# Winograd weight sums formed by accumulating DMA, more Winograd chunk pairs, and a shared tile ring for those sums and the final gain

A Trainium2 kernel in Tile, reviewed for correctness before it was run.

## The reference

~~~python
import math
import jax, jax.numpy as jnp
from jax import lax
import numpy as np
D_MODEL = 4096
BATCH = 1
SEQ = 256
DEPTH = 1
N_META = 16
ATTN_HEADS = 16
HEAD_DIM = 128
D_ATTN = ATTN_HEADS * HEAD_DIM
D_CONV = D_MODEL - D_ATTN
CONV_GROUPS = 16
CONV_WIDTH = 3
D_MIX = D_ATTN + D_CONV
D_IN = 4 * D_ATTN + 4 * D_CONV
Q_BLOCK = 128
EPS = 1e-6
kernel_name = "hymba_stickbreak_shortconv_hybrid"
def rmsnorm(x, g):
    xf = x.astype(jnp.float32)
    y = xf * lax.rsqrt(jnp.mean(xf * xf, axis=-1, keepdims=True) + EPS)
    return (y * g.astype(jnp.float32)).astype(x.dtype)
def group_rmsnorm(x, g, groups):
    shp = x.shape
    xf = x.astype(jnp.float32).reshape(shp[:-1] + (groups, shp[-1] // groups))
    y = xf * lax.rsqrt(jnp.mean(xf * xf, axis=-1, keepdims=True) + EPS)
    return (y.reshape(shp) * g.astype(jnp.float32)).astype(x.dtype)
def stick_breaking_attention(q, k, v):
    L = q.shape[2]
    scale = 1.0 / math.sqrt(HEAD_DIM)
    bounds = [(0, min(N_META, L))] + [(s, min(s + Q_BLOCK, L)) for s in range(N_META, L, Q_BLOCK)]
    outs = []
    for q0, q1 in bounds:
        qb = q[:, :, q0:q1].astype(jnp.float32)
        kb = k[:, :, :q1].astype(jnp.float32)
        vb = v[:, :, :q1].astype(jnp.float32)
        z = jnp.einsum('bhqd,bhkd->bhqk', qb, kb) * scale
        t_pos = jnp.arange(q0, q1)[:, None]
        s_pos = jnp.arange(q1)[None, :]
        mask = s_pos < t_pos
        log_beta = jax.nn.log_sigmoid(z)
        log_keep = jnp.where(mask, jax.nn.log_sigmoid(-z), 0.0)
        after = lax.cumsum(log_keep, axis=3, reverse=True) - log_keep
        a = jnp.where(mask, jnp.exp(log_beta + after), 0.0)
        outs.append(jnp.einsum('bhqk,bhkd->bhqd', a, vb))
    return jnp.concatenate(outs, axis=2).astype(v.dtype)
def short_conv(u, w):
    L = u.shape[1]
    up = jnp.pad(u, ((0, 0), (CONV_WIDTH - 1, 0), (0, 0)))
    y = up[:, 0:L] * w[0]
    for i in range(1, CONV_WIDTH):
        y = y + up[:, i:i + L] * w[i]
    return y
def hybrid_layer(x, norm_g, w_in, conv_w, attn_norm_g, conv_norm_g, w_out):
    B, L, _ = x.shape
    h = rmsnorm(x, norm_g)
    p = h @ w_in
    cuts = [D_ATTN, 2 * D_ATTN, 3 * D_ATTN, 4 * D_ATTN,
            4 * D_ATTN + D_CONV, 4 * D_ATTN + 2 * D_CONV, 4 * D_ATTN + 3 * D_CONV]
    q, k, v, g_attn, b_conv, c_conv, h_conv, z_conv = jnp.split(p, cuts, axis=-1)
    def heads(t):
        return t.reshape(B, L, ATTN_HEADS, HEAD_DIM).transpose(0, 2, 1, 3)
    o = stick_breaking_attention(heads(q), heads(k), heads(v))
    o = o.transpose(0, 2, 1, 3).reshape(B, L, D_ATTN)
    o = group_rmsnorm(o * jax.nn.silu(g_attn), attn_norm_g, ATTN_HEADS)
    y = b_conv * short_conv(c_conv * h_conv, conv_w)
    y = group_rmsnorm(y * jax.nn.silu(z_conv), conv_norm_g, CONV_GROUPS)
    return x + jnp.concatenate([o, y], axis=-1) @ w_out
def setup_inputs(seed: int = 0) -> dict:
    key = jax.random.key(seed)
    ks = jax.random.split(key, 10)
    f32 = jnp.float32
    x = jax.random.normal(ks[0], (BATCH, SEQ, D_MODEL), f32)
    meta_tokens = jax.random.normal(ks[1], (N_META, D_MODEL), f32)
    norm_g = 1.0 + 0.01 * jax.random.normal(ks[2], (DEPTH, D_MODEL), f32)
    w_in = jax.random.normal(ks[3], (DEPTH, D_MODEL, D_IN), f32) * (D_MODEL ** -0.5)
    conv_w = jax.random.normal(ks[4], (DEPTH, CONV_WIDTH, D_CONV), f32) * (CONV_WIDTH ** -0.5)
    attn_norm_g = 1.0 + 0.01 * jax.random.normal(ks[5], (DEPTH, D_ATTN), f32)
    conv_norm_g = 1.0 + 0.01 * jax.random.normal(ks[6], (DEPTH, D_CONV), f32)
    w_out = jax.random.normal(ks[7], (DEPTH, D_MIX, D_MODEL), f32) * (D_MIX ** -0.5)
    final_norm_g = 1.0 + 0.01 * jax.random.normal(ks[8], (D_MODEL,), f32)
    return {"x": x, "meta_tokens": meta_tokens, "norm_g": norm_g, "w_in": w_in,
            "conv_w": conv_w, "attn_norm_g": attn_norm_g, "conv_norm_g": conv_norm_g,
            "w_out": w_out, "final_norm_g": final_norm_g}
def reference(x, meta_tokens, norm_g, w_in, conv_w, attn_norm_g, conv_norm_g, w_out, final_norm_g):
    B = x.shape[0]
    meta = jnp.broadcast_to(meta_tokens.astype(x.dtype)[None], (B, N_META, D_MODEL))
    hs = jnp.concatenate([meta, x], axis=1)
    for l in range(DEPTH):
        hs = hybrid_layer(hs, norm_g[l], w_in[l], conv_w[l], attn_norm_g[l],
                          conv_norm_g[l], w_out[l])
    return rmsnorm(hs, final_norm_g)[:, N_META:]
_drawn_inputs = setup_inputs
def setup_inputs(seed=0):
    import zlib
    import numpy as np
    out = dict(_drawn_inputs(seed))
    spreads = {}
    factors = {'norm_g': 4.176, 'attn_norm_g': 8.0, 'conv_norm_g': 8.0, 'final_norm_g': 5.659}
    for name, (base, spread) in spreads.items():
        noise = np.random.default_rng([zlib.crc32(name.encode()), seed]).standard_normal(out[name].shape)
        drawn = base * np.exp(spread * noise) if base else spread * noise
        out[name] = __import__('jax').numpy.asarray(drawn.astype(out[name].dtype))
    for name, factor in factors.items():
        out[name] = (out[name] * factor).astype(out[name].dtype)
    return out
~~~

## The kernel before

This version passed the check below.

~~~python
import math
from contextlib import ExitStack
import concourse.bass as bass
import concourse.tile as tile
from concourse import mybir
from concourse._compat import with_exitstack
F32 = mybir.dt.float32
F32R = mybir.dt.float32r
I32 = mybir.dt.int32
AF = mybir.ActivationFunctionType
ALU = mybir.AluOpType
AX = mybir.AxisListType
P = 128
D = 4096
KC = D // P
SEQ = 256
META = 16
L = SEQ + META
XROW = 320
HEADS = 16
UNITS = 32
UNITS_PER = 16
GROUPS = 8
EPS = 1e-6
ZW = 416
NEG = -1.0e30
SEED = float(0x5F1FFFF9)
NA = 2.38924456
NB = 0.703952253
RS = -0.375 * NB
WARM = 10
LOADS, SPLITS, RING = 8, 5, 6
SJ = (4, 6, 8, 10, 12, 14)
G0, CW0, AG0, CG0, NPAR = 0, 32, 80, 96, 112
@with_exitstack
def kernel_body(ctx, tc, xt, xin, xm, par, fg, w1, w2, out):
    nc = tc.nc
    const = ctx.enter_context(tc.tile_pool(name="const", bufs=1))
    wk = ctx.enter_context(tc.tile_pool(name="wk", bufs=1))
    wp = ctx.enter_context(tc.tile_pool(name="wp", bufs=4))
    wp.tile([P, 8], F32, name="pad_w", bufs=1)
    pp = ctx.enter_context(tc.tile_pool(name="pp", bufs=1, space=bass.MemoryType.PSUM))
    dp = ctx.enter_context(tc.tile_pool(name="dp", bufs=1, space=bass.MemoryType.DRAM))
    turn = [0]
    hd = {}
    def bank(nm, i=None):
        if i is None:
            i = turn[0] % 8 if "w_out" in hd else 4 + turn[0] % 4
            turn[0] += 1
        return pp.tile([P, 512], F32, tag=f"b{i}", name=nm)
    ones = wk.tile([P, P], F32, tag="zl", name="ones")
    nc.vector.memset(ones, 1.0 / P)
    warm = bank("warm")
    for _ in range(WARM):
        nc.tensor.matmul(out=warm[:, :P], lhsT=ones, rhs=ones, start=True, stop=True)
    pt = const.tile([P, NPAR], F32, name="pt")
    nc.sync.dma_start(out=pt, in_=par)
    pieces = []
    ends = {}
    fin = {}
    ms = [("m", g) for g in range(GROUPS - 1)]
    for g in range(GROUPS):
        for j in range(KC // 2):
            pieces += [(q, g, j) for q in ("ABTU" if g and j in SJ else "AB")]
            if g == 0 and 4 <= j < 13:
                pieces.append(("x", j - 4))
        fin[g] = len(pieces) - 1
        for u, b in ((0, 0), (0, 1), (1, 0), (1, 1), (0, 2), (0, 3), (1, 2), (1, 3)):
            for kc in range(4):
                pieces.append(("p", (2 * g + u, b), kc))
            ends.setdefault(g, []).append(len(pieces) - 1)
            if g == GROUPS - 1 and b == 2 + u:
                pieces += ms[2 * u:2 * u + 2]
    n1 = len(pieces)
    for nb in range(9):
        for kc in range(16 if nb < 7 else 8):
            pieces.append(("o", nb, kc))
            if nb == 0 and kc in (5, 6, 8):
                pieces.append(ms[4 + (kc - 4) // 2])
    n = len(pieces)
    where, c1, c2 = {}, 0, 0
    for i, p in enumerate(pieces):
        if p[0] in "pAB":
            where[i] = w1[c1]
            c1 += 1
        elif p[0] == "o":
            where[i] = w2[c2]
            c2 += 1
    mixd = [dp.tile([P, 4, SEQ], F32, name=f"mixd{g}") for g in range(GROUPS - 1)]
    ident = const.tile([P, P], F32, name="ident")
    nc.vector.memset(ident, 0.0)
    nc.gpsimd.affine_select(out=ident, in_=ident, pattern=[[-1, P]], compare_op=ALU.not_equal, fill=1.0,
                            base=0, channel_multiplier=1)
    eight = const.tile([P, META], F32, name="eight")
    nc.vector.memset(eight, 1.0)
    nc.gpsimd.affine_select(out=eight, in_=eight, pattern=[[-8, META]], compare_op=ALU.is_ge, fill=0.0,
                            base=0, channel_multiplier=1)
    nc.gpsimd.affine_select(out=eight, in_=eight, pattern=[[8, META]], compare_op=ALU.is_ge, fill=0.0,
                            base=7, channel_multiplier=-1)
    at = const.tile([P, 4 * P], F32, name="at")
    nc.vector.memset(at[:, :P], 0.0)
    a3 = const.tile([META, P], F32, name="a3")
    nc.vector.memset(a3, 0.0)
    zmask = const.tile([P, L], F32, name="zmask")
    nc.vector.memset(zmask, 0.0)
    nc.gpsimd.affine_select(out=zmask[:, L - P:], in_=zmask[:, L - P:], pattern=[[-1, P]],
                            compare_op=ALU.is_gt, fill=NEG, base=0, channel_multiplier=1)
    one = const.tile([P, 1], F32, name="one")
    nc.vector.memset(one, 1.0)
    half = const.tile([P, 1], F32, name="half")
    nc.vector.memset(half, 0.5)
    rstd = const.tile([P, L], F32, name="rstd")
    rt = const.tile([P, 2], F32, name="rt")
    rq = const.tile([P, 2], F32, name="rq")
    rt2 = const.tile([P, 2], F32, name="rt2")
    fac = const.tile([P, 8], F32, name="fac")
    sq9 = const.tile([P, 9], F32, name="sq9")
    def rsqrt_raw(src, n, eps, x, y, t):
        v = nc.vector
        v.tensor_scalar(out=x, in0=src, scalar1=eps, scalar2=None, op0=ALU.add)
        v.tensor_scalar(out=y.bitcast(I32), in0=x.bitcast(I32), scalar1=-0.5, scalar2=SEED,
                        op0=ALU.mult, op1=ALU.add)
        v.tensor_tensor(out=t, in0=y, in1=y, op=ALU.mult)
        v.tensor_tensor(out=t, in0=t, in1=x, op=ALU.mult)
        v.scalar_tensor_tensor(out=y, in0=t, scalar=-NA, in1=y, op0=ALU.add, op1=ALU.mult)
        v.scalar_tensor_tensor(out=t, in0=y, scalar=NB * NB, in1=y, op0=ALU.mult, op1=ALU.mult)
        v.tensor_tensor(out=t, in0=t, in1=x, op=ALU.mult)
        v.scalar_tensor_tensor(out=t, in0=t, scalar=-10.0 / 3.0, in1=t, op0=ALU.add, op1=ALU.mult)
        v.scalar_tensor_tensor(out=y, in0=t, scalar=5.0, in1=y, op0=ALU.add, op1=ALU.mult)
        return y
    def small(nm):
        return [wk.tile([P, 4], F32, tag=f"sm{i}", name=f"{nm}{i}") for i in range(3)]
    xctx = ExitStack()
    xp = xctx.enter_context(tc.tile_pool(name="xp", bufs=1, side="right"))
    xs = [xp.tile([P, 4, 2, XROW], F32R, name=f"xs{j}") for j in range(8)]
    xp.tile([P, 40], F32, name="pad_x")
    sctx = ExitStack()
    sp = sctx.enter_context(tc.tile_pool(name="sp", bufs=1))
    S = {j: sp.tile([P, 2, 4, P], F32R, name=f"sum{j}") for j in SJ}
    xr = {}
    def load_x(j, parts=1):
        t = wk.tile([P, 2, L], F32, tag="cb" if j % 2 else "cq", name=f"xr{j}")
        for i in range(parts):
            c = slice(2 * i // parts, 2 * (i + 1) // parts)
            nc.sync.dma_start(out=t[:, c, :], in_=xt[:, 2 * j + c.start:2 * j + c.stop, :])
        xr[j] = t
    def prep_x(j, parts=1):
        t = xr.pop(j)
        x = xs[j // 2][:, 2 * (j % 2):2 * (j % 2) + 2, :, :L]
        for i in range(2):
            g = pt[:, G0 + 2 * j + i:G0 + 2 * j + i + 1]
            if i or parts == 2:
                nc.vector.tensor_scalar(out=t[:, i, :], in0=t[:, i, :], scalar1=g, scalar2=None, op0=ALU.mult)
            else:
                nc.scalar.mul(out=t[:, i, :], in_=t[:, i, :], mul=g)
            if parts == 2:
                nc.scalar.copy(out=x[:, i, 0, :], in_=t[:, i, :])
                nc.vector.tensor_tensor(out=x[:, i, 1, :], in0=t[:, i, :], in1=x[:, i, 0, :].bitcast(F32), op=ALU.subtract)
        if parts == 1:
            nc.scalar.copy(out=x[:, :, 0, :], in_=t)
            nc.vector.tensor_tensor(out=x[:, :, 1, :], in0=t, in1=x[:, :, 0, :].bitcast(F32), op=ALU.subtract)
        if j not in SJ:
            return
        a11, a21 = t[:, 0, META:META + P], t[:, 0, META + P:]
        a12, a22 = t[:, 1, META:META + P], t[:, 1, META + P:]
        f = wk.tile([P, 4, P], F32, tag="u2", name=f"sf{j}", bufs=2)
        v = nc.gpsimd
        v.tensor_tensor(out=f[:, 0, :], in0=a21, in1=a22, op=ALU.add)
        v.tensor_tensor(out=f[:, 2, :], in0=a11, in1=a21, op=ALU.subtract)
        v.tensor_tensor(out=f[:, 1, :], in0=f[:, 0, :], in1=a11, op=ALU.subtract)
        v.tensor_tensor(out=f[:, 3, :], in0=a12, in1=f[:, 1, :], op=ALU.subtract)
        nc.scalar.copy(out=S[j][:, 0], in_=f)
        nc.vector.tensor_tensor(out=S[j][:, 1], in0=f, in1=S[j][:, 0].bitcast(F32), op=ALU.subtract)
    mixh, mixl = [], []
    def open_mix(g0):
        if g0 == 0:
            sctx.close()
        mixp = ctx.enter_context(tc.tile_pool(name=f"mixp{g0}", bufs=1))
        mixh.extend(mixp.tile([P, 4, SEQ], F32R, name=f"mixh{g}") for g in range(g0, g0 + 4))
        mixl.extend(mixp.tile([P, 4, SEQ], F32R, name=f"mixl{g}") for g in range(g0, g0 + 4))
    raws, splits, keep = {}, {}, {}
    def load(i):
        p = pieces[i]
        if p[0] in "TU":
            return
        if p[:2] == ("A", 0) and p[2] > 0:
            load_x(p[2])
        t = wp.tile([P, 1024], F32, tag="raw", name=f"raw{i}", bufs=5)
        raws[i] = t
        if p[0] == "x":
            if p[1] < 8:
                r, c = divmod(p[1], 4)
                nc.sync.dma_start(out=t, in_=xin[r * P:(r + 1) * P, c * 1024:(c + 1) * 1024])
            else:
                nc.sync.dma_start(out=t[:, :512], in_=xm)
        elif p[0] == "m":
            nc.sync.dma_start(out=t.rearrange("p (a b) -> p a b", a=4), in_=mixd[p[1]])
        elif i < 2:
            for h in range(2):
                nc.sync.dma_start(out=t[:, 512 * h:512 * h + 512], in_=where[i][:, 512 * h:512 * h + 512])
                if i == 0 and h == 0:
                    nc.sync.dma_start(out=xr[0][:, 1:, :], in_=xt[:, 1:2, :])
        else:
            nc.sync.dma_start(out=t, in_=where[i])
    sums = {}
    def split(i):
        p = pieces[i]
        if p[:2] == ("A", 0):
            prep_x(p[2], 2 if p[2] == 0 else 1)
        parts = 2 if i < 2 else 1
        if p[0] == "x":
            t = raws.pop(i)
            w = 1024 if p[1] < 8 else 512
            nc.scalar.activation(out=t[:, :w], in_=t[:, :w], func=AF.Square, accum_out=sq9[:, p[1]:p[1] + 1])
            return
        if p[0] == "m":
            t = raws.pop(i).rearrange("p (a b) -> p a b", a=4)
            h, lo = mixh[p[1]], mixl[p[1]]
            nc.scalar.copy(out=h, in_=t)
            nc.vector.tensor_tensor(out=lo, in0=t, in1=h.bitcast(F32), op=ALU.subtract)
            return
        t = sums.pop(p) if p[0] in "TU" else raws.pop(i)
        two = p[0] in "AB" and p[1] and p[2] in SJ
        w = 512 if two and p[0] == "B" else 1024
        if i in keep:
            h, lo = keep[i]
        else:
            h = wp.tile([P, 1024], F32R, tag="wh", name=f"wh{i}", bufs=RING)
            lo = wp.tile([P, 1024], F32R, tag="wl", name=f"wl{i}", bufs=RING)
        for q in range(parts):
            c = slice(q * w // parts, (q + 1) * w // parts)
            nc.scalar.copy(out=h[:, c], in_=t[:, c])
            nc.vector.tensor_tensor(out=lo[:, c], in0=t[:, c], in1=h[:, c].bitcast(F32), op=ALU.subtract)
        splits[i] = (h, lo)
        if two and p[0] == "A":
            sums[p] = t
        elif two:
            a = sums.pop(("A",) + p[1:])
            s = wp.tile([P, 1024], F32, tag="tt", name=f"t{i}", bufs=1)
            for q in range(2):
                c = slice(512 * q, 512 * q + 512)
                nc.vector.tensor_tensor(out=s[:, c], in0=a[:, c], in1=t[:, 512:], op=ALU.subtract)
            nc.vector.tensor_tensor(out=a[:, 512:], in0=a[:, 512:], in1=s[:, :512], op=ALU.add)
            nc.vector.tensor_tensor(out=a[:, :512], in0=t[:, :512], in1=a[:, 512:], op=ALU.subtract)
            sums[("T",) + p[1:]], sums[("U",) + p[1:]] = s, a
    psum = {}
    def mm_k(ps, b, k, h, lo):
        x = xs[k // 4][:, k % 4, :, :L]
        s = 0 if b < 2 else META - 2
        o = ps[:, s:L]
        nc.tensor.matmul(out=o, lhsT=h, rhs=x[:, 0, s:], start=k == 0, stop=False)
        nc.tensor.matmul(out=o, lhsT=h, rhs=x[:, 1, s:], start=False, stop=False)
        nc.tensor.matmul(out=o, lhsT=lo, rhs=x[:, 0, s:], start=False, stop=k == KC - 1)
    def mm_p(key, j, a, h, lo):
        o = psum[key]
        last = left[key] == 1
        nc.tensor.matmul(out=o, lhsT=a[1], rhs=h, start=key not in begun, stop=False)
        begun.add(key)
        nc.tensor.matmul(out=o, lhsT=a[0], rhs=h, start=False, stop=False)
        nc.tensor.matmul(out=o, lhsT=a[0], rhs=lo, start=False, stop=last)
        left[key] -= 1
    begun, left = set(), {}
    D11, D12, D21, D22, P1, P5, P7, P6 = range(8)
    def works(i):
        _, g, j = pieces[i]
        lo_, hi_ = slice(0, 512), slice(512, 1024)
        def a(t, kk):
            k = 2 * j + kk
            return [xs[k // 4][:, k % 4, q, META + t * P:META + (t + 1) * P] for q in range(2)]
        if g == 0 or j not in SJ:
            return {"A": ((D11, a(0, 0), lo_), (D21, a(1, 0), lo_), (D12, a(0, 1), hi_), (D22, a(1, 1), hi_)),
                    "B": ((D11, a(0, 1), lo_), (D21, a(1, 1), lo_), (D12, a(0, 0), hi_), (D22, a(1, 0), hi_))}
        def s(q):
            return [S[j][:, 0, q - 1], S[j][:, 1, q - 1]]
        return {"A": ((P1, a(0, 0), lo_), (D12, s(4), hi_)), "B": ((D11, a(0, 1), lo_),),
                "T": ((P5, s(1), lo_), (P7, s(3), hi_)), "U": ((D21, a(1, 1), lo_), (P6, s(2), hi_))}
    for i, p in enumerate(pieces):
        if p[0] in "ABTU":
            for q, _, _ in works(i)[p[0]]:
                left[p[1], q] = left.get((p[1], q), 0) + 1
    def mm_in(i):
        p = pieces[i]
        if p[0] in "xm":
            return
        wh, wl = splits.pop(i)
        if p[0] == "p":
            _, (u, b), kc = p
            if kc == 0:
                psum[u, b, "p"] = bank(f"mm{u}_{b}")
            for kk in range(8):
                c = slice(kk * P, (kk + 1) * P)
                mm_k(psum[u, b, "p"], b, kc * 8 + kk, wh[:, c], wl[:, c])
            return
        for q, st, c in works(i)[p[0]]:
            key = p[1], q
            if key not in begun:
                psum[key] = bank(f"P{q}_{p[1]}", q)
            mm_p(key, p[2], st, wh[:, c], wl[:, c])
    tasks = []
    def later(at, fn, *args):
        tasks.append((at, fn, args))
    def run_tasks(i):
        ready = [t for t in tasks if t[0] <= i]
        for t in ready:
            tasks.remove(t)
        for t in sorted(ready, key=lambda t: t[0]):
            t[1](*t[2])
    V, A, G, T = nc.vector, nc.scalar, nc.gpsimd, nc.tensor
    def finish_stats():
        sst = wk.tile([P, 4], F32, tag="sm3", name="sst")
        V.tensor_reduce(out=sst[:, 0:1], in_=sq9[:, 0:4], axis=AX.X, op=ALU.add)
        V.tensor_reduce(out=sst[:, 1:2], in_=sq9[:, 4:8], axis=AX.X, op=ALU.add)
        V.tensor_copy(out=sst[:, 2:3], in_=sq9[:, 8:9])
        rep = wk.tile([P, 3, P], F32, tag="u2", name="rep", bufs=2)
        for i in range(3):
            V.tensor_scalar(out=rep[:, i, :], in0=ones, scalar1=sst[:, i:i + 1], scalar2=None, op0=ALU.mult)
        ss = bank("ss_x")
        T.matmul(out=ss[:, :META], lhsT=rep[:, 2, :], rhs=eight, start=True, stop=True)
        T.matmul(out=ss[:, META:META + P], lhsT=rep[:, 0, :], rhs=ident, start=True, stop=True)
        T.matmul(out=ss[:, META + P:L], lhsT=rep[:, 1, :], rhs=ident, start=True, stop=True)
        m = wk.tile([P, L], F32, tag="zm", name="xmean")
        V.tensor_scalar(out=m, in0=ss[:, :L], scalar1=1.0 / 32.0, scalar2=None, op0=ALU.mult)
        x, y, t = (wk.tile([P, L], F32, tag=q, name=f"st{q}", bufs=2 if q == "u2" else 1) for q in ("u2", "zl", "kT1"))
        u = rsqrt_raw(m, L, EPS, x, y, t)
        V.tensor_scalar(out=rstd, in0=u, scalar1=RS, scalar2=None, op0=ALU.mult)
        V.tensor_scalar(out=sst[:, :2], in0=sst[:, :2], scalar1=1.0 / D, scalar2=None, op0=ALU.mult)
        u = rsqrt_raw(sst[:, :2], 2, EPS, *(q[:, :2] for q in small("rt")))
        V.tensor_scalar(out=rt, in0=u, scalar1=RS, scalar2=None, op0=ALU.mult)
        V.tensor_scalar(out=rq, in0=rt, scalar1=1.0 / math.sqrt(P), scalar2=None, op0=ALU.mult)
        V.tensor_tensor(out=rt2, in0=rt, in1=rt, op=ALU.mult)
        for q in range(4):
            V.tensor_scalar(out=fac[:, 2 * q:2 * q + 2], in0=rt if q < 2 else rt2, scalar1=RS, scalar2=None,
                            op0=ALU.mult)
    def blocks(dst, src, n):
        d = dst.rearrange("p (c x) -> p c x", c=n)
        s = src.rearrange("p (c x) -> p c x", c=n)
        for i in range(4):
            for j in range(4):
                o = d[32 * j:32 * j + 32, :, 32 * i:32 * i + 32]
                x = s[32 * i:32 * i + 32, :, 32 * j:32 * j + 32]
                if (i + j) % 2:
                    V.tensor_copy(out=o, in_=x)
                else:
                    A.copy(out=o, in_=x)
    cy = {}
    def k_block(u, src):
        kt = wk.tile([P, L], F32, tag=f"kT{u % 2}", name=f"kT{u}")
        V.tensor_tensor(out=kt, in0=src, in1=rstd, op=ALU.mult)
        hd[u, "k"] = kt
    def v_block(u, src, at_):
        vt = wk.tile([P, L + META], F32, tag="vt", name=f"vt{u}")
        G.memset(vt[:, L:L + META], 0.0)
        V.tensor_tensor(out=vt[:, :L], in0=src, in1=rstd, op=ALU.mult)
        def vtrans():
            y = wk.tile([P, 416], F32, tag="zs", name=f"yv{u}")
            V.transpose(out=y[:, :L + META], in_=vt[:, :L + META])
            vv = wk.tile([P, 2 * P], F32, tag=f"vv{u % 2}", name=f"vv{u}")
            blocks(vv, y[:, :2 * P], 2)
            v3 = wk.tile([META, P], F32, tag=f"v3{u % 2}", name=f"v3{u}")
            for i in range(4):
                A.copy(out=v3[:, 32 * i:32 * i + 32], in_=y[32 * i:32 * i + META, 2 * P:2 * P + 32])
            hd[u, "v"] = (vv, v3)
        later(at_, vtrans)
    def c_block(u, src):
        c = wk.tile([P, SEQ + 2], F32, tag="cc", name=f"cc{u}")
        V.tensor_tensor(out=c, in0=src, in1=rstd[:, META - 2:], op=ALU.mult)
        hd[u, "c"] = c
    def h_block(u, src, at_):
        c = hd.pop((u, "c"))
        V.tensor_tensor(out=c, in0=src, in1=c, op=ALU.mult)
        def conv():
            V.tensor_tensor(out=c, in0=c, in1=rstd[:, META - 2:], op=ALU.mult)
            y = wk.tile([P, SEQ], F32, tag=f"cy{u % 2}", name=f"cy{u}")
            w = [pt[:, CW0 + 3 * u + i:CW0 + 3 * u + i + 1] for i in range(3)]
            V.tensor_scalar(out=y, in0=c[:, 0:SEQ], scalar1=w[0], scalar2=None, op0=ALU.mult)
            V.scalar_tensor_tensor(out=y, in0=c[:, 1:SEQ + 1], scalar=w[1], in1=y, op0=ALU.mult, op1=ALU.add)
            V.scalar_tensor_tensor(out=y, in0=c[:, 2:SEQ + 2], scalar=w[2], in1=y, op0=ALU.mult, op1=ALU.add)
            cy[u] = y
        later(at_, conv)
    def plain_block(u, b, e):
        ps = psum.pop((u, b, "p"))
        if b == 0:
            k_block(u, ps[:, :L])
        elif b == 1:
            v_block(u, ps[:, :L], e + 4 if u % 2 == 0 else e + 2)
        elif b == 2:
            c_block(u, ps[:, META - 2:L])
        else:
            h_block(u, ps[:, META - 2:L], e + 1)
    gr = {}
    def evict_sums(g):
        cq = wk.tile([P, 2, 512], F32, tag="cq", name=f"cq{g}")
        cb = wk.tile([P, 2, 512], F32, tag="cb", name=f"cb{g}")
        gr[g] = dict(cq=cq, cb=cb)
        if g == 0:
            return
        p1, p5, p7, p6 = (psum.pop((g, q)) for q in (P1, P5, P7, P6))
        A.copy(out=cq[:, 0], in_=p1)
        V.tensor_tensor(out=cb[:, 0], in0=p6, in1=cq[:, 0], op=ALU.add)
        V.tensor_tensor(out=cq[:, 1], in0=p7, in1=cb[:, 0], op=ALU.add)
        V.scalar_tensor_tensor(out=cb[:, 0], in0=p5, scalar=-1.0, in1=cb[:, 0], op0=ALU.mult, op1=ALU.add)
        V.scalar_tensor_tensor(out=cb[:, 1], in0=p5, scalar=-1.0, in1=cq[:, 1], op0=ALU.mult, op1=ALU.add)
    def evict(g):
        s = gr[g]
        for q, d in ((D11, s["cq"][:, 0]), (D21, s["cq"][:, 1]), (D12, s["cb"][:, 0]), (D22, s["cb"][:, 1])):
            if g:
                V.tensor_tensor(out=d, in0=psum.pop((g, q)), in1=d, op=ALU.add)
            else:
                A.copy(out=d, in_=psum.pop((g, q)))
        for c, q in (("cq", "h"), ("cb", "c")):
            v = s[c].rearrange("p t (u w x) -> p t u w x", u=2, w=2)
            s[q] = v[:, :, :, 0, :], v[:, :, :, 1, :]
    def silu(g, q):
        z = gr[g][q][1]
        s = wk.tile([P, 2, 2, P], F32, tag="u2", name=f"sg{q}{g}", bufs=2)
        for t in range(2):
            A.activation(out=s[:, t], in_=z[:, t], func=AF.Sigmoid, scale=rt[:, t:t + 1])
            G.tensor_tensor(out=z[:, t], in0=z[:, t], in1=s[:, t], op=ALU.mult)
    def conv_out(g):
        bb, z = gr[g]["c"]
        for t in range(2):
            G.tensor_tensor(out=z[:, t], in0=z[:, t], in1=bb[:, t], op=ALU.mult)
            for u in range(2):
                y = cy[2 * g + u].rearrange("p (t x) -> p t x", t=2)
                G.tensor_tensor(out=z[:, t, u], in0=z[:, t, u], in1=y[:, t], op=ALU.mult)
    def norm(g, q):
        y = gr[g][q][1]
        f = 0 if q == "h" else 4
        ss = wk.tile([P, 4], F32, tag="sm3", name=f"ss{q}{g}")
        j = wk.tile([P, P], F32, tag="junk", name=f"j{q}{g}")
        for t in range(2):
            for u in range(2):
                A.activation(out=j, in_=y[:, t, u], func=AF.Square, scale=(rt if q == "h" else rt2)[:, t:t + 1],
                             accum_out=ss[:, 2 * u + t:2 * u + t + 1])
        V.tensor_scalar(out=ss, in0=ss, scalar1=1.0 / P, scalar2=None, op0=ALU.mult)
        r = rsqrt_raw(ss, 4, EPS, *small(f"n{q}{g}_"))
        V.tensor_tensor(out=ss, in0=r, in1=fac[:, f:f + 4], op=ALU.mult)
        for t in range(2):
            for u in range(2):
                A.mul(out=y[:, t, u], in_=y[:, t, u], mul=ss[:, 2 * u + t:2 * u + t + 1])
    def mix_t(g, q, u, o):
        y = gr[g][q][1]
        for t in range(2):
            T.transpose(out=o[:, t * P:(t + 1) * P], in_=y[:, t, u], identity=ident)
    def mix_out(g, q, us, o):
        m0 = 0 if q == "h" else 2
        gc = AG0 if q == "h" else CG0
        for i, u in enumerate(us):
            p = o[:, i * SEQ:(i + 1) * SEQ]
            gn = pt[:, gc + 2 * g + u:gc + 2 * g + u + 1]
            if g < GROUPS - 1:
                m = wk.tile([P, SEQ], F32, tag="u2", name=f"mf{q}{g}_{u}", bufs=2)
                A.mul(out=m, in_=p, mul=gn)
                A.dma_start(out=mixd[g][:, m0 + u, :], in_=m)
            else:
                h, lo = mixh[g][:, m0 + u, :], mixl[g][:, m0 + u, :]
                A.mul(out=h, in_=p, mul=gn)
                V.scalar_tensor_tensor(out=lo, in0=p, scalar=gn, in1=h.bitcast(F32), op0=ALU.mult, op1=ALU.subtract)
    def q_t(g):
        q = gr[g]["h"][0]
        o = bank(f"qT{g}")
        for u in range(2):
            for t in range(2):
                c = (2 * u + t) * P
                T.transpose(out=o[:, c:c + P], in_=q[:, t, u], identity=ident)
        A.copy(out=q, in_=o.rearrange("p (u t x) -> p t u x", u=2, t=2))
    def scores(g, u):
        q = gr[g]["h"][0]
        kt = hd[2 * g + u, "k"]
        z = bank(f"z{g}_{u}")
        T.matmul(out=z[:, :144], lhsT=q[:, 0, u], rhs=kt[:, :144], start=True, stop=True)
        T.matmul(out=z[:, 144:ZW], lhsT=q[:, 1, u], rhs=kt, start=True, stop=True)
        zm = wk.tile([P, 448], F32, tag="zm", name=f"zm{g}_{u}")[:, :ZW]
        V.scalar_tensor_tensor(out=zm[:, :144], in0=z[:, :144], scalar=rq[:, 0:1], in1=zmask[:, P:],
                               op0=ALU.mult, op1=ALU.add)
        V.scalar_tensor_tensor(out=zm[:, 144:], in0=z[:, 144:ZW], scalar=rq[:, 1:2], in1=zmask,
                               op0=ALU.mult, op1=ALU.add)
        l = wk.tile([P, 448], F32, tag="zl", name=f"zl{g}_{u}")[:, :ZW]
        A.activation(out=l, in_=zm, func=AF.Abs)
        A.activation(out=l, in_=l, func=AF.Tanh, scale=0.5)
        A.activation(out=l, in_=l, func=AF.Ln, scale=0.5, bias=half)
        gr[g]["z", u] = zm, l
    def weights(g, u):
        zm, l = gr[g].pop(("z", u))
        s = wk.tile([P, 416], F32, tag="zs", name=f"zs{g}_{u}")
        V.scalar_tensor_tensor(out=s, in0=zm, scalar=0.0, in1=l, op0=ALU.max, op1=ALU.subtract)
        for c, n in ((0, 144), (144, L)):
            V.tensor_tensor_scan(out=l[:, c:c + n][:, ::-1], data0=one.broadcast_to([P, n]),
                                 data1=s[:, c:c + n][:, ::-1], initial=0.0, op0=ALU.mult, op1=ALU.add)
        V.tensor_tensor(out=s, in0=zm, in1=l, op=ALU.subtract)
        za = wk.tile([P, 448], F32, tag="zm", name=f"za{g}_{u}")
        G.memset(za[:, 3 * P:], 0.0)
        a = za[:, P:3 * P].rearrange("p (a b) -> p a b", a=2)
        A.activation(out=a, in_=s[:, :288].rearrange("p (a b) -> p a b", a=2)[:, :, :P], func=AF.Exp)
        A.activation(out=za[:, :P], in_=s[:, 272:400], func=AF.Exp)
        A.activation(out=za[:, 3 * P:3 * P + META], in_=s[:, P:P + META], func=AF.Exp)
        A.activation(out=za[:, 3 * P + 32:3 * P + 32 + META], in_=s[:, 400:], func=AF.Exp)
        gr[g]["za", u] = za
    def trans(g, u):
        za = gr[g].pop(("za", u))
        y = wk.tile([P, 448], F32, tag="zl", name=f"ya{g}_{u}")
        V.transpose(out=y, in_=za)
        blocks(at[:, P:], y[:, :3 * P], 3)
        V.tensor_copy(out=at[:META, P - META:P], in_=y[96:96 + META, 400:416])
        V.tensor_copy(out=a3[:, P - META:], in_=y[96:96 + META, 432:448])
    def po_mm(g, u, o):
        vv, v3 = hd[2 * g + u, "v"]
        T.matmul(out=o[:, :P], lhsT=at[:, 2 * P:3 * P], rhs=vv[:, :P], start=True, stop=False)
        T.matmul(out=o[:, :P], lhsT=at[:, :P], rhs=vv[:, P:], start=False, stop=True)
        T.matmul(out=o[:, P:SEQ], lhsT=at[:, 3 * P:], rhs=vv[:, :P], start=True, stop=False)
        T.matmul(out=o[:, P:SEQ], lhsT=at[:, P:2 * P], rhs=vv[:, P:], start=False, stop=False)
        T.matmul(out=o[:, P:SEQ], lhsT=a3, rhs=v3, start=False, stop=True)
    def po_out(g, u, o):
        gt = gr[g]["h"][1][:, :, u]
        V.tensor_tensor(out=gt, in0=o[:, :SEQ].rearrange("p (t x) -> p t x", t=2), in1=gt, op=ALU.mult)
    def conv_t(us):
        o = bank(f"ct{us[0]}")
        for n, u in enumerate(us):
            for t in range(2):
                T.transpose(out=o[:, n * SEQ + t * P:n * SEQ + (t + 1) * P], in_=cy[u][:, t * P:(t + 1) * P], identity=ident)
        for n, u in enumerate(us):
            A.copy(out=cy[u], in_=o[:, n * SEQ:(n + 1) * SEQ])
    def po(g, u):
        o = bank(f"po{g}_{u}")
        po_mm(g, u, o)
        po_out(g, u, o)
    def mix(g, q):
        o = bank(f"mx{q}{g}")
        for u in range(2):
            mix_t(g, q, u, o[:, u * SEQ:(u + 1) * SEQ])
        mix_out(g, q, (0, 1), o)
    def plan_group(g):
        f = fin[g]
        later(f + 1, silu, g, "h")
        later(f + 1, silu, g, "c")
        later(f + 2, q_t, g)
        for u, z in ((0, f + 6), (1, f + 15)):
            later(z, scores, g, u)
            later(z + 3, weights, g, u)
            later(z + 5, trans, g, u)
            later(z + 8, po, g, u)
        later(f + 25, norm, g, "h")
        later(f + 29 if g < GROUPS - 1 else n1 + 1, mix, g, "h")
        e = ends[g][7]
        later(e + 2, conv_t, (2 * g, 2 * g + 1))
        later(e + 3, conv_out, g)
        later(e + 5, norm, g, "c")
        later(e + 8, mix, g, "c")
    res, fgs, acc, sqs = [], {}, [], []
    def open_tail():
        hd["w_out"] = True
        xctx.close()
        open_mix(4)
        tp = ctx.enter_context(tc.tile_pool(name="tp", bufs=1, side="right"))
        res.extend(tp.tile([P, D], F32, name=f"res{t}") for t in range(2))
        acc.extend(tp.tile([P, 1], F32, name=f"acc{t}") for t in range(2))
        sqs.extend(tp.tile([P, 1], F32, name=f"sq{t}") for t in range(2))
        fgs["pool"] = tp
        for ci in range(n - 8, n - RING):
            keep[ci] = (tp.tile([P, 1024], F32R, name=f"kh{ci}"), tp.tile([P, 1024], F32R, name=f"kl{ci}"))
        tp.tile([P, 24], F32, name="pad_k")
    def cols(nb):
        return (nb * 512, 512) if nb < 7 else (3584 + (nb - 7) * 256, 256)
    def load_res(nb):
        c, w = cols(nb)
        for t in range(2):
            nc.sync.dma_start(out=res[t][:, c:c + w], in_=xin[t * P:(t + 1) * P, c:c + w])
        f = fgs["pool"].tile([P, 512], F32, tag="fg", name=f"fg{nb}", bufs=2)
        nc.sync.dma_start(out=f[:, :w], in_=fg[:, c:c + w].broadcast_to([P, w]))
        fgs[nb] = f
    def mm_out(i, ts):
        _, nb, kc = pieces[i]
        wh, wl = splits[i]
        _, w = cols(nb)
        nm = 1024 // w
        if kc == 0:
            for t in ts:
                psum["o", nb, t] = bank(f"mo{nb}_{t}")
        for t in ts:
            for kk in range(nm):
                m = nm * kc + kk
                h = wh[:, kk * w:(kk + 1) * w]
                lo = wl[:, kk * w:(kk + 1) * w]
                o = psum["o", nb, t][:, :w]
                mh = mixh[m // 4][:, m % 4, t * P:(t + 1) * P]
                ml = mixl[m // 4][:, m % 4, t * P:(t + 1) * P]
                T.matmul(out=o, lhsT=ml, rhs=h, start=m == 0, stop=False)
                T.matmul(out=o, lhsT=mh, rhs=h, start=False, stop=False)
                T.matmul(out=o, lhsT=mh, rhs=lo, start=False, stop=m == UNITS - 1)
    def out_block(nb, t):
        c, w = cols(nb)
        r = res[t][:, c:c + w]
        y = wk.tile([P, 512], F32, tag="u2", name=f"y{nb}_{t}", bufs=2)[:, :w]
        V.tensor_tensor(out=y, in0=psum.pop(("o", nb, t))[:, :w], in1=r, op=ALU.add)
        j = bank(f"junk{nb}_{t}")
        A.activation(out=j[:, :w], in_=y, func=AF.Square, accum_out=sqs[t] if nb else acc[t])
        V.tensor_tensor(out=r, in0=y, in1=fgs[nb][:, :w], op=ALU.mult)
        if 0 < nb < 8:
            V.tensor_tensor(out=acc[t], in0=acc[t], in1=sqs[t], op=ALU.add)
        if nb == 7:
            V.tensor_scalar(out=acc[t], in0=acc[t], scalar1=1.0 / D, scalar2=EPS, op0=ALU.mult, op1=ALU.add)
    def finish(t):
        x, xb, y, ys, u = (const.tile([P, 1], F32, name=f"fin{t}_{i}") for i in range(5))
        v = nc.vector
        v.scalar_tensor_tensor(out=x, in0=sqs[t], scalar=1.0 / D, in1=acc[t], op0=ALU.mult, op1=ALU.add)
        v.tensor_scalar(out=y.bitcast(I32), in0=x.bitcast(I32), scalar1=-0.5, scalar2=SEED,
                        op0=ALU.mult, op1=ALU.add)
        v.tensor_scalar(out=xb, in0=x, scalar1=NB * NB, scalar2=None, op0=ALU.mult)
        v.tensor_scalar(out=u, in0=y, scalar1=y, scalar2=x, op0=ALU.mult, op1=ALU.mult)
        v.tensor_scalar(out=y, in0=u, scalar1=-NA, scalar2=y, op0=ALU.add, op1=ALU.mult)
        v.tensor_scalar(out=u, in0=y, scalar1=y, scalar2=xb, op0=ALU.mult, op1=ALU.mult)
        v.tensor_scalar(out=ys, in0=y, scalar1=RS, scalar2=None, op0=ALU.mult)
        v.tensor_scalar(out=u, in0=u, scalar1=-10.0 / 3.0, scalar2=u, op0=ALU.add, op1=ALU.mult)
        v.tensor_scalar(out=u, in0=u, scalar1=5.0, scalar2=ys, op0=ALU.add, op1=ALU.mult)
        c = 0
        for w, eng in ((256, v), (512, nc.scalar), (1024, v), (1024, nc.scalar), (1280, v)):
            r = res[t][:, c:c + w]
            if eng is v:
                v.tensor_scalar(out=r, in0=r, scalar1=u, scalar2=None, op0=ALU.mult)
            else:
                nc.scalar.mul(out=r, in_=r, mul=u)
            nc.sync.dma_start(out=out[t * P:(t + 1) * P, c:c + w], in_=r)
            c += w
    load_x0 = wk.tile([P, 2, L], F32, tag="cq", name="xr0")
    nc.sync.dma_start(out=load_x0[:, :1, :], in_=xt[:, :1, :])
    xr[0] = load_x0
    loaded, halved = 0, 0
    for g in range(GROUPS):
        plan_group(g)
    tasks.sort(key=lambda t: t[0])
    later(fin[0], finish_stats)
    for i in range(1 - SPLITS, n):
        ahead = min(4, max(0, i - (n - 16) + 5))
        while loaded < min(i + LOADS + ahead + 1, n):
            load(loaded)
            loaded += 1
        while halved < min(i + SPLITS + ahead + 1, n):
            split(halved)
            halved += 1
        if i < 0:
            continue
        p = pieces[i]
        if i < n1:
            mm_in(i)
            if p[0] == "p" and p[2] == 3:
                plain_block(*p[1], i)
            if p[0] == ("U" if p[1] else "B") and p[2] == SJ[-1]:
                evict_sums(p[1])
                if p[1] == GROUPS - 1:
                    open_mix(0)
            if i in fin.values():
                evict(pieces[i][1])
        elif p[0] == "o":
            if not res:
                open_tail()
            _, nb, kc = p
            final = nb == 8
            mm_out(i, (0,) if final else (0, 1))
            if kc == 3:
                load_res(nb)
            if kc == (15 if nb < 7 else 7):
                for t in (0,) if final else (0, 1):
                    out_block(nb, t)
        run_tasks(i)
    assert not tasks
    finish(0)
    for i in range(n - 8, n):
        mm_out(i, (1,))
    out_block(8, 1)
    finish(1)
def _w1(w_in, np):
    w = w_in.reshape(KC, P, 8, HEADS, P).transpose(2, 3, 1, 0, 4)
    q, k, v, g, b, c, h, z = w
    kinds = (k, v, c, h)
    out = []
    for gr in range(GROUPS):
        us = 2 * gr, 2 * gr + 1
        n1 = [t[u] for u in us for t in (q, g)]
        n2 = [t[u] for u in us for t in (b, z)]
        for j in range(KC // 2):
            k1, k2 = 2 * j, 2 * j + 1
            out.append(np.concatenate([t[:, k1] for t in n1] + [t[:, k2] for t in n2], axis=1))
            out.append(np.concatenate([t[:, k2] for t in n1] + [t[:, k1] for t in n2], axis=1))
        for u, kind in ((0, 0), (0, 1), (1, 0), (1, 1), (0, 2), (0, 3), (1, 2), (1, 3)):
            for kc in range(4):
                out.append(kinds[kind][us[u]][:, 8 * kc:8 * kc + 8].reshape(P, 1024))
    return np.ascontiguousarray(np.stack(out))
def kernel(**inputs):
    import numpy as np
    import concourse.bacc as bacc
    from concourse.bass_utils import run_bass_kernel_spmd
    x = np.ascontiguousarray(np.asarray(inputs["x"])[0])
    meta = np.asarray(inputs["meta_tokens"])
    w_in = np.asarray(inputs["w_in"])[0]
    w_out = np.asarray(inputs["w_out"])[0]
    xt = np.concatenate([meta, x], axis=0).T.reshape(KC, P, L).transpose(1, 0, 2)
    w1 = _w1(w_in, np)
    w = w_out.reshape(2, GROUPS, 2, P, D).transpose(1, 0, 2, 3, 4).reshape(UNITS, P, D)
    wide = w[:, :, :3584].reshape(16, 2, P, 7, 512).transpose(3, 0, 2, 1, 4).reshape(112, P, 1024)
    thin = w[:, :, 3584:].reshape(8, 4, P, 2, 256).transpose(3, 0, 2, 1, 4).reshape(16, P, 1024)
    w2 = np.concatenate([wide, thin], axis=0)
    par = np.concatenate([
        np.asarray(inputs["norm_g"])[0].reshape(KC, P).T,
        np.asarray(inputs["conv_w"])[0].reshape(3, HEADS, P).transpose(2, 1, 0).reshape(P, 48),
        np.asarray(inputs["attn_norm_g"])[0].reshape(HEADS, P).T,
        np.asarray(inputs["conv_norm_g"])[0].reshape(HEADS, P).T,
    ], axis=1)
    arrays = {
        "xt": np.ascontiguousarray(xt),
        "xin": x,
        "xm": np.ascontiguousarray(meta.reshape(P, 512)),
        "par": np.ascontiguousarray(par),
        "fg": np.ascontiguousarray(np.asarray(inputs["final_norm_g"]).reshape(1, D)),
        "w1": w1,
        "w2": w2,
    }
    nc = bacc.Bacc("TRN2", target_bir_lowering=False, num_devices=1, dynamic_dma_scratch_size=256)
    args = [nc.dram_tensor(n, a.shape, mybir.dt.from_np(a.dtype), kind="ExternalInput").ap()
            for n, a in arrays.items()]
    o = nc.dram_tensor("out", (SEQ, D), F32, kind="ExternalOutput").ap()
    with tile.TileContext(nc) as tc:
        kernel_body(tc, *args, o)
    r = run_bass_kernel_spmd(nc, [arrays], core_ids=[0])
    return r.results[0]["out"].reshape(1, SEQ, D)
~~~

## The change

The change widens the Winograd treatment of the q/g/b/z projections from six chunk pairs to eight. It flips signs in the scheme so that the first two weight combinations become plain sums. Those sums are built by the DMA engines: a broadcast load of one half-tile, followed by an accumulating load of the other piece, which takes two subtractions off VectorE for each pair. The double-buffered `tt` ring that holds the sums is reused in the tail for the final norm gain, so total SBUF use stays about level.

~~~diff
--- before.py
+++ after.py
@@ -29,9 +29,9 @@
 NB = 0.703952253
 RS = -0.375 * NB
 WARM = 10
 LOADS, SPLITS, RING = 8, 5, 6
-SJ = (4, 6, 8, 10, 12, 14)
+SJ = (4, 5, 7, 8, 10, 11, 13, 14)
 G0, CW0, AG0, CG0, NPAR = 0, 32, 80, 96, 112
 @with_exitstack
 def kernel_body(ctx, tc, xt, xin, xm, par, fg, w1, w2, out):
     nc = tc.nc
@@ -164,12 +164,12 @@
         a11, a21 = t[:, 0, META:META + P], t[:, 0, META + P:]
         a12, a22 = t[:, 1, META:META + P], t[:, 1, META + P:]
         f = wk.tile([P, 4, P], F32, tag="u2", name=f"sf{j}", bufs=2)
         v = nc.gpsimd
-        v.tensor_tensor(out=f[:, 0, :], in0=a21, in1=a22, op=ALU.add)
+        v.tensor_tensor(out=f[:, 0, :], in0=a21, in1=a22, op=ALU.subtract)
         v.tensor_tensor(out=f[:, 2, :], in0=a11, in1=a21, op=ALU.subtract)
         v.tensor_tensor(out=f[:, 1, :], in0=f[:, 0, :], in1=a11, op=ALU.subtract)
-        v.tensor_tensor(out=f[:, 3, :], in0=a12, in1=f[:, 1, :], op=ALU.subtract)
+        v.tensor_tensor(out=f[:, 3, :], in0=a12, in1=f[:, 1, :], op=ALU.add)
         nc.scalar.copy(out=S[j][:, 0], in_=f)
         nc.vector.tensor_tensor(out=S[j][:, 1], in0=f, in1=S[j][:, 0].bitcast(F32), op=ALU.subtract)
     mixh, mixl = [], []
     def open_mix(g0):
@@ -182,8 +182,14 @@
     def load(i):
         p = pieces[i]
         if p[0] in "TU":
             return
+        if p[0] == "A" and p[1] and p[2] in SJ:
+            s = wp.tile([P, 1024], F32, tag="tt", name=f"t{i}", bufs=2)
+            nc.sync.dma_start(out=s.rearrange("p (a b) -> p a b", a=2),
+                              in_=where[i + 1][:, 512:].unsqueeze(1).broadcast_to([P, 2, 512]))
+            nc.gpsimd.dma_start(out=s, in_=where[i], accum_op=ALU.add)
+            sums[("T",) + p[1:]] = s
         if p[:2] == ("A", 0) and p[2] > 0:
             load_x(p[2])
         t = wp.tile([P, 1024], F32, tag="raw", name=f"raw{i}", bufs=5)
         raws[i] = t
@@ -231,19 +237,15 @@
             c = slice(q * w // parts, (q + 1) * w // parts)
             nc.scalar.copy(out=h[:, c], in_=t[:, c])
             nc.vector.tensor_tensor(out=lo[:, c], in0=t[:, c], in1=h[:, c].bitcast(F32), op=ALU.subtract)
         splits[i] = (h, lo)
-        if two and p[0] == "A":
+        if two:
             sums[p] = t
-        elif two:
-            a = sums.pop(("A",) + p[1:])
-            s = wp.tile([P, 1024], F32, tag="tt", name=f"t{i}", bufs=1)
-            for q in range(2):
-                c = slice(512 * q, 512 * q + 512)
-                nc.vector.tensor_tensor(out=s[:, c], in0=a[:, c], in1=t[:, 512:], op=ALU.subtract)
-            nc.vector.tensor_tensor(out=a[:, 512:], in0=a[:, 512:], in1=s[:, :512], op=ALU.add)
-            nc.vector.tensor_tensor(out=a[:, :512], in0=t[:, :512], in1=a[:, 512:], op=ALU.subtract)
-            sums[("T",) + p[1:]], sums[("U",) + p[1:]] = s, a
+        elif p[0] == "T":
+            a, b = sums.pop(("A",) + p[1:]), sums.pop(("B",) + p[1:])
+            nc.vector.tensor_tensor(out=a[:, 512:], in0=a[:, 512:], in1=t[:, :512], op=ALU.add)
+            nc.vector.tensor_tensor(out=a[:, :512], in0=b[:, :512], in1=a[:, 512:], op=ALU.add)
+            sums[("U",) + p[1:]] = a
     psum = {}
     def mm_k(ps, b, k, h, lo):
         x = xs[k // 4][:, k % 4, :, :L]
         s = 0 if b < 2 else META - 2
@@ -397,10 +399,10 @@
         p1, p5, p7, p6 = (psum.pop((g, q)) for q in (P1, P5, P7, P6))
         A.copy(out=cq[:, 0], in_=p1)
         V.tensor_tensor(out=cb[:, 0], in0=p6, in1=cq[:, 0], op=ALU.add)
         V.tensor_tensor(out=cq[:, 1], in0=p7, in1=cb[:, 0], op=ALU.add)
-        V.scalar_tensor_tensor(out=cb[:, 0], in0=p5, scalar=-1.0, in1=cb[:, 0], op0=ALU.mult, op1=ALU.add)
-        V.scalar_tensor_tensor(out=cb[:, 1], in0=p5, scalar=-1.0, in1=cq[:, 1], op0=ALU.mult, op1=ALU.add)
+        V.tensor_tensor(out=cb[:, 0], in0=p5, in1=cb[:, 0], op=ALU.subtract)
+        V.tensor_tensor(out=cb[:, 1], in0=p5, in1=cq[:, 1], op=ALU.subtract)
     def evict(g):
         s = gr[g]
         for q, d in ((D11, s["cq"][:, 0]), (D21, s["cq"][:, 1]), (D12, s["cb"][:, 0]), (D22, s["cb"][:, 1])):
             if g:
@@ -564,9 +566,9 @@
     def load_res(nb):
         c, w = cols(nb)
         for t in range(2):
             nc.sync.dma_start(out=res[t][:, c:c + w], in_=xin[t * P:(t + 1) * P, c:c + w])
-        f = fgs["pool"].tile([P, 512], F32, tag="fg", name=f"fg{nb}", bufs=2)
+        f = wp.tile([P, 1024], F32, tag="tt", name=f"fg{nb}", bufs=2)
         nc.sync.dma_start(out=f[:, :w], in_=fg[:, c:c + w].broadcast_to([P, w]))
         fgs[nb] = f
     def mm_out(i, ts):
         _, nb, kc = pieces[i]
@@ -713,9 +715,9 @@
         "fg": np.ascontiguousarray(np.asarray(inputs["final_norm_g"]).reshape(1, D)),
         "w1": w1,
         "w2": w2,
     }
-    nc = bacc.Bacc("TRN2", target_bir_lowering=False, num_devices=1, dynamic_dma_scratch_size=256)
+    nc = bacc.Bacc("TRN2", target_bir_lowering=False, num_devices=1, dynamic_dma_scratch_size=1024)
     args = [nc.dram_tensor(n, a.shape, mybir.dt.from_np(a.dtype), kind="ExternalInput").ap()
             for n, a in arrays.items()]
     o = nc.dram_tensor("out", (SEQ, D), F32, kind="ExternalOutput").ap()
     with tile.TileContext(nc) as tc:
~~~

## The check

The check is the build for the chip, then a run in the instruction-level simulator with its race detector on. The run must end, and the outputs must be finite and agree with the reference within bounds. The ways it can end:

A. it passes
B. a data race: two accesses to the same memory (SBUF, PSUM or DRAM) that nothing orders, a PSUM bank conflict among them
C. a semaphore race: a wait that different increments can meet, or an increment or clear that is not ordered with a wait and can change what the wait sees
D. deadlock or hang: instructions wait on each other for ever, whether the build finds the cycle, the simulator stops, or the run times out
E. NaN or inf turns up in an output or on the way
F. wrong values: finite, but they differ from the reference by more than the check allows
G. a read of memory that was never written or still holds another tile's data, or an access out of bounds
H. the build refuses the kernel: no space, an operand or instruction that the hardware rules do not allow, or a check of the builder such as low-precision accumulation
I. the chip stops the program with an error

## The review, before the run

**Algebra.** Piece A is [B11|B22] and piece B is [B21|B12]. The DMA tile becomes [B11+B12 | B22+B12].
- The T branch makes `a[:, 512:]` = T2 = B11+B12+B22 and `a[:, :512]` = B21+T2.
- On the token side S1 = A21−A22, S2 = S1−A11, S3 = A11−A21, S4 = A12+S2.
- C12 = p5 − (P1+P6) + S4·B22. Expanding, the S2 terms cancel and A11·B12 + A12·B22 remains.
- C21 = P1+P6+P7 + A22(B21+T2) reduces to A21·B11 + A22·B21.
- C22 = p5 − (P1+P6+P7) reduces to A21·B12 + A22·B22.
- C11 = P1 + A12·B21 is untouched.

`evict_sums` computes `cb[:, 0]` and `cb[:, 1]` as p5 minus U2 and U3, which matches. Each instruction has one PSUM input. `where[i + 1]` is the matching B piece because pieces are emitted in the order A, B, T, U.

**The `tt` tile.** The sync DMA writes all 1024 columns. The GpSimd DMA with `accum_op=ALU.add` then writes the same bytes, so Tile has a write-after-write edge and waits for the first completion. `split(T)` reads after the second DMA. Nothing is accumulated onto unwritten bytes. Accumulation is issued from GpSimd, the only path the Trainium skill's "DMA: Bandwidth & Descriptors" page allows for it. Both sides are fp32, so there is no cast. The repeated access pattern is on the source, not the destination.

**Slots of `tt`.** Loads run 8 pieces ahead and splits 5. Tile j is live in the trace from A_j−8 to A_j−3. For the neighbours 4 and 5, A5 = A4+4, so two tiles are live. A7 = A4+10 is loaded at A4+2, after T5 splits at A4+1. Two slots are enough.

**Raw slots.** B is now held until T splits, and A until U splits. Every release needs only its own A, B and `tt`, never a later raw tile. Five slots cannot lock up. A stalled load only waits.

**`wh`/`wl` ring.** It still holds pieces i to i+5, six slots, as before.

**PSUM.** P1, P5, P7 and P6 use banks 4–7 from j=4. The previous group's last bank user, `mix(g, "c")` at e+8, is traced before A4 at e+9, because the first SJ entry is unchanged. `left` is counted from `works`, so stop flags follow the new SJ. D22 still starts at j=0 and stops at j=15.

**Lifetime of S.** `SJ[-1]` is still 14, so `open_mix(0)` follows the last use of S in group 7. Odd j now reads S sources from the `cb` slot. Tile tracks that reuse.

**fg.** It has two slots of `tt`. Each tile is written over `:w` and read over `:w`, and released after `out_block(nb, 1)`, the same pattern as before.

**Space**, bytes per partition, small tiles rounded to 32:

| Pool | Bytes |
|---|---|
| const | 6336 |
| wk | 27680 |
| wp | 77856 |
| xp | 82080 |
| S or mixp0 | 32768 |
| Main-phase total | 226720 |

The tail is 34016 + 77856 + 65536 + 49376 = 226784, exactly the old tail peak, since `fg` left `tp` as `tt` doubled. With 1024 bytes of DMA scratch the peak is 227808 against 229376. It fits with about 1.5 KiB spare.

**Descriptor scratch.** The accumulating DMA has 128 rows of 4 KiB, about 9 write descriptors per engine. At 16 bytes each, 1024 bytes per partition gives 64 entries. This fits, with several DMAs outstanding.

**Numerics.** Sums have the same magnitude as before, and hi/lo splitting is applied after the fp32 sum. Eight pairs instead of six raise the error slightly.

Least trusted place: the new SWDGE accumulate with its small scratch and the tight SBUF total, both build-time matters.

A 81%, B 3%, C 1%, D 2%, E 1%, F 4%, G 1%, H 6%, I 1%.

Forecast: A

## The result

The version passed the check. It also gave the right result on a Trainium2 chip.

## An earlier try

An earlier version of this change was refused by the build:

~~~text
ValueError: Not enough space for pool "tp" with 52.21875 kb per partition, max_allocated=0 in MemoryType.SB. There was 50.34375 kb per partition left
  Pool allocated at kernel.py:559
  line 727, in kernel: kernel_body(tc, *args, o)
~~~

From that version to this one:

~~~diff
--- before.py
+++ after.py
@@ -181,16 +181,14 @@
     raws, splits, keep = {}, {}, {}
     def load(i):
         p = pieces[i]
-        if p[0] == "U":
+        if p[0] in "TU":
             return
-        if p[0] == "T":
-            ab = where[i - 2], where[i - 1]
+        if p[0] == "A" and p[1] and p[2] in SJ:
             s = wp.tile([P, 1024], F32, tag="tt", name=f"t{i}", bufs=2)
             nc.sync.dma_start(out=s.rearrange("p (a b) -> p a b", a=2),
-                              in_=ab[1][:, 512:].unsqueeze(1).broadcast_to([P, 2, 512]))
-            nc.gpsimd.dma_start(out=s, in_=ab[0], accum_op=ALU.add)
-            sums[p] = s
-            return
+                              in_=where[i + 1][:, 512:].unsqueeze(1).broadcast_to([P, 2, 512]))
+            nc.gpsimd.dma_start(out=s, in_=where[i], accum_op=ALU.add)
+            sums[("T",) + p[1:]] = s
         if p[:2] == ("A", 0) and p[2] > 0:
             load_x(p[2])
         t = wp.tile([P, 1024], F32, tag="raw", name=f"raw{i}", bufs=5)
@@ -240,13 +238,12 @@
             nc.scalar.copy(out=h[:, c], in_=t[:, c])
             nc.vector.tensor_tensor(out=lo[:, c], in0=t[:, c], in1=h[:, c].bitcast(F32), op=ALU.subtract)
         splits[i] = (h, lo)
-        if two and p[0] == "A":
+        if two:
             sums[p] = t
-        elif two:
-            a = sums.pop(("A",) + p[1:])
-            s = sums[("T",) + p[1:]]
-            nc.vector.tensor_tensor(out=a[:, 512:], in0=a[:, 512:], in1=s[:, :512], op=ALU.add)
-            nc.vector.tensor_tensor(out=a[:, :512], in0=t[:, :512], in1=a[:, 512:], op=ALU.add)
+        elif p[0] == "T":
+            a, b = sums.pop(("A",) + p[1:]), sums.pop(("B",) + p[1:])
+            nc.vector.tensor_tensor(out=a[:, 512:], in0=a[:, 512:], in1=t[:, :512], op=ALU.add)
+            nc.vector.tensor_tensor(out=a[:, :512], in0=b[:, :512], in1=a[:, 512:], op=ALU.add)
             sums[("U",) + p[1:]] = a
     psum = {}
     def mm_k(ps, b, k, h, lo):
@@ -570,7 +567,7 @@
         c, w = cols(nb)
         for t in range(2):
             nc.sync.dma_start(out=res[t][:, c:c + w], in_=xin[t * P:(t + 1) * P, c:c + w])
-        f = fgs["pool"].tile([P, 512], F32, tag="fg", name=f"fg{nb}", bufs=2)
+        f = wp.tile([P, 1024], F32, tag="tt", name=f"fg{nb}", bufs=2)
         nc.sync.dma_start(out=f[:, :w], in_=fg[:, c:c + w].broadcast_to([P, w]))
         fgs[nb] = f
     def mm_out(i, ts):
@@ -719,7 +716,7 @@
         "w1": w1,
         "w2": w2,
     }
-    nc = bacc.Bacc("TRN2", target_bir_lowering=False, num_devices=1, dynamic_dma_scratch_size=256)
+    nc = bacc.Bacc("TRN2", target_bir_lowering=False, num_devices=1, dynamic_dma_scratch_size=1024)
     args = [nc.dram_tensor(n, a.shape, mybir.dt.from_np(a.dtype), kind="ExternalInput").ap()
             for n, a in arrays.items()]
     o = nc.dram_tensor("out", (SEQ, D), F32, kind="ExternalOutput").ap()
~~~

## Which parts matter

Each of these was run through the same check:

- the change without its part at lines 235 to 245 (from `if two and p[0] == "A":`) of the kernel before: was refused by the build ("AssertionError: In a pool, same tags must have the same bufs, align_bytes and offset, but bufs 1 != 2 or align_bytes 32 != 32 or offset None != None for tt /   line 728, in kernel: kernel_body(tc, *args, o) /   line 644, in kernel_body: split(halved)")
- the change without its part at lines 568 to 717 (from `f = fgs["pool"].tile([P, 512], F32, tag="fg", name=f"fg{nb}", bufs=2)`) of the kernel before: was refused by the build ("ValueError: Not enough space for pool "tp" with 52.21875 kb per partition, max_allocated=0 in MemoryType.SB. There was 50.34375 kb per partition left /   Pool allocated at kernel.py:556 /   line 724, in kernel: kernel_body(tc, *args, o)")

## Why

**Space is the place the runs decide.** The earlier try kept `fg` as a two-slot tag inside pool `tp`. The build refused it: `tp` wanted 52.21875 kb and 50.34375 kb was left. The version without its last part (the old `fg` line and the old scratch size) was refused with the same two figures.

The working version takes `f = wp.tile([P, 1024], F32, tag="tt", name=f"fg{nb}", bufs=2)`. Two fp32 tiles of 512 columns are 4 KiB, so `tp` falls to 48.21875 KiB. The larger scratch adds 768 bytes. If it is reserved byte for byte, about 1.4 KiB stays free.

The eight `sum` tiles need 32 KiB. That equals the eight tiles of the `mixp0` pool, which opens after `sctx.close()`, so longer `SJ` does not raise that peak.

**One tag, one slot count.** With the old split code left in, the build refused the kernel because `tt` had both `bufs=1` and `bufs=2`. That run shows the parts depend on each other. It does not test the arithmetic.

**The accumulating DMA.** The sync DMA writes all of `s`. Then `nc.gpsimd.dma_start(out=s, in_=where[i], accum_op=ALU.add)` adds onto the same bytes. The Trainium skill's page "DMA: Bandwidth & Descriptors" says an accumulate reads its destination and writes it later, that nothing holds the bytes in between, and that the earlier DMA's semaphore has to be waited for. Both calls name the tile `s`, so Tile records the dependency and supplies that wait. The repeated half is on the source side, so no destination element is named twice. With the two calls swapped, the first would add onto unwritten bytes and the second would overwrite the sum (not run).

**The signs.** Token side: S1 = A21−A22, S2 = S1−A11, S3 = A11−A21, S4 = A12+S2. Weight side: `T` holds B11+B12 and B22+B12, and `U` holds B21+T2 and T2 = B11+B12+B22.

P5−P1−P6 equals A11·B12 + A11·B22 − A21·B22 + A22·B22. Adding S4·B22 leaves A11·B12 + A12·B22. The other two combined outputs close in the same way. Reverting one sign in `prep_x` or `evict_sums` alone would give finite wrong values (not run).

**Slots of `tt`.** Piece A is loaded 8 trips before its matmul, and T is split 3 trips before A's matmul. Adjacent pairs are four pieces apart, so the next tile is traced one trip before the older one's last reader. Two tiles are live, and there are two slots. A chunk's tile never needs a later tile in order to be released.

**Raw tiles.** A is held until `split` of U, as before, and B now until `split` of T. `tt` is loaded before raw A and raw B in code order. Everything that frees A belongs to the same chunk or to earlier pieces.

**PSUM.** `SJ` still starts at 4. In groups after the first, its A piece stands at e+9, where e is the previous group's last piece. The last conv-side task, `later(e + 8, mix, g, "c")`, is traced before P1, P5, P7 and P6 take banks 4 to 7. An `SJ` starting at 3 would put P1 at e+7, ahead of that task (not run).

**Not settled.** No run keeps the new `fg` line with scratch 256, so the need for 1024 bytes is not shown. No run isolates the move of the `tt` load from T's place to A's place. The error margin and the speed are not shown.

## On a chip

This version also gave the right result on a Trainium2 chip, so for this program the question is closed for the runs made. A simulator pass alone would leave open how the chip itself treats an accumulate issued behind a plain load of the same bytes: by the Trainium skill's DMA page neither queue nor engine orders the two, only the completion wait does, and that wait rests here on Tile. Speed on the chip is not shown.

## The review in hindsight

The review chose A and was right. Two steps decided it: expanding all the Winograd products with the new signs, and adding up the SBUF pools to show that `fg` leaving `tp` pays for the second `tt` slot. The earlier refusal and the run without the last part confirm the second step.

Its figure for the spare room is slightly off. By its pool sums, 51712 bytes should be left for `tp` with scratch 256. The tool text gives 50.34375 kb, which is 51552 bytes. The spare room is therefore nearer 1.4 KiB than "about 1.5 KiB spare". This does not change the answer.

"Every release needs only its own A, B and `tt`" leaves out the `wh`/`wl` slots that `split` of T and U also take. Those are freed by matmuls of earlier pieces, so the conclusion stands.

"At 16 bytes each, 1024 bytes per partition gives 64 entries" assumes a ring layout that no line or run above shows.

## What to carry to other kernels

When a change adds a slot to a ring, add up every pool alive at the same time: here 4 KiB more in one pool made a different pool, opened later, fail to fit. All uses of one tag in a pool must state the same `bufs`, so changes to a shared ring have to move together. When a DMA accumulates into a tile, find the full first write and the completion wait between the two, and keep the accumulate on GpSimd. When a factorised product changes a sign, expand every output again.
